# A change to a kernel

A Trainium2 kernel in raw Bass. Each change is traced through the code before it is run; then its result is given, and at the end why.

## The inputs

From the reference program:

~~~python
D_MODEL = 1024
BATCH = 1
SEQ = 256
DEPTH = 2
CTX_LEN = 256
GRID_W = 64
EPS = 1e-6
BR_WIDTH = D_MODEL // 2
N_BRANCH = 3
DA_SUB = 64
DA_VDIM = 2 * DA_SUB
DA_HEADS = BR_WIDTH // DA_VDIM
DA_QK = DA_HEADS * 2 * DA_SUB
BLOCK_Q = 128
ROPE_BASE = 10000.0
ROPE_NF = DA_SUB // 4
HY_WIDTH = BR_WIDTH
HY_SHORT = 3
HY_BANDS = 16
HY_EMB = 1 + 2 * HY_BANDS
HY_HIDDEN = 64
HY_TARGET = 1e-2
HY_FAST_DECAY = 0.3
HY_SLOW_DECAY = 1.5
HY_MIN_DECAY = math.log(HY_TARGET) / HY_SLOW_DECAY
HY_MAX_DECAY = math.log(HY_TARGET) / HY_FAST_DECAY
GM_WIDTH = BR_WIDTH
GM_GROUPS = 8
GM_CHUNK = 128
COL_K = 0
COL_V = COL_K + DA_QK
COL_Q = COL_V + BR_WIDTH
COL_GA = COL_Q + DA_QK
COL_HY = COL_GA + BR_WIDTH
COL_GB = COL_HY + 3 * HY_WIDTH
COL_GM = COL_GB + BR_WIDTH
COL_GC = COL_GM + 2 * GM_WIDTH
COL_MG = COL_GC + BR_WIDTH
COL_END = COL_MG + N_BRANCH * D_MODEL
DEPTH_2 = 1
HEAD_DIM = 64
ROPE_DIM = HEAD_DIM // 4
ROPE_THETA = 500000.0
NORM_EPS = 1e-6
ATTN_SCALE = HEAD_DIM ** -0.5
def setup_inputs(seed=0):
    out = dict(first_inputs(seed))
    for name, value in second_inputs(seed + 1).items():
        if name != "x":
            out[name + "_2"] = value
    return out
def setup_inputs(seed=0):
    import zlib
    import numpy as np
    out = dict(_drawn_inputs(seed))
    spreads = {}
    factors = {'ada_b': 2.77,
     'da_lambda': 6.628,
     'da_subln': 5.5,
     'hy_short_b': 3.892,
     'gm_ln_g': 8.0,
     'gm_ln_b': 8.0,
     'gm_bs': 3.044,
     'nsa_q_gain_2': 6.534,
     'nsa_kc_gain_2': 8.0,
     'nsa_ks_gain_2': 8.0,
     'nsa_kw_gain_2': 8.0,
     'nsa_pe_k_2': 8.0,
     'nsa_pe_v_2': 3.997,
     'moba_q_gain_2': 6.482,
     'moba_k_gain_2': 7.4,
     'g_ple_2': 3.849}
    for name, (base, spread) in spreads.items():
        noise = np.random.default_rng([zlib.crc32(name.encode()), seed]).standard_normal(out[name].shape)
        drawn = base * np.exp(spread * noise) if base else spread * noise
        out[name] = __import__('jax').numpy.asarray(drawn.astype(out[name].dtype))
    for name, factor in factors.items():
        out[name] = (out[name] * factor).astype(out[name].dtype)
    return out
~~~

## The kernel

This version passes the check below. Parts that the changes do not touch are left out, as marked.

~~~python
import math
import numpy as np
import concourse.bass as bass
from concourse import mybir
F32 = mybir.dt.float32
F32R = mybir.dt.float32r
I32 = mybir.dt.int32
ACT = mybir.ActivationFunctionType
ALU = mybir.AluOpType
AXX = mybir.AxisListType.X
P = 128
D = 1024
KT = D // P
TOK = 256
# ... lines 15 to 20 left out
RAW = 4
SPLIT = 4
# ... lines 23 to 35 left out
FRONT = 4 * len(FRONT_ADA)
LANDINGS = 8
# ... lines 38 to 74 left out
        self.t, self.kind, self.l, self.j, self.n, self.use = t, kind, l, j, n, use
def plan():
    tiles, extra, uses = [], {}, 0
# ... lines 78 to 109 left out
        for kind in ("q", "k") if l else ("k", "q"):
# ... lines 111 to 176 left out
    for pair in range(4):
# ... lines 178 to 192 left out
class Kernel:
# ... lines 194 to 198 left out
    def __init__(self, nc, ins, out):
        self.nc, self.ins, self.out = nc, ins, out
        self.tiles, self.extra = plan()
        self.first = {}
        for T in self.tiles:
# ... lines 204 to 206 left out
        M, G = self.M, self.G
# ... lines 208 to 212 left out
    def mark(self, sem, *key):
        self.count[sem] = self.count.get(sem, 0) + 1
        if self.dry:
            assert key not in self.table, key
            self.table[key] = (sem, self.count[sem])
            return None, 1
        assert self.table[key] == (sem, self.count[sem]), key
        return self.sems[sem], 1
    def at(self, *key):
        if self.dry:
            return None, 0
        sem, value = self.table[key]
        return self.sems[sem], value
# ... lines 226 to 255 left out
    def memory(self):
        nc, sb = self.nc, self.sb
        self.G = [nc.alloc_psum_tensor(f"gemm_bank{i}", [P, 512], F32) for i in range(4)]
        self.M = [nc.alloc_psum_tensor(f"misc_bank{i}", [P, 512], F32) for i in range(4)]
        self.raw = sb("raw", [P, RAW, 1024])
        self.whi = sb("whi", [P, SPLIT, 1024], F32R)
        self.wlo = sb("wlo", [P, SPLIT, 1024], F32R)
        self.x = sb("x", [P, KT, ALL])
        at = nc.sbuf_base
# ... lines 265 to 267 left out
        at = nc.sbuf_base
        self.arena = sb("arena", [P, 24, ALL])
        self.arena_r = nc.alloc_sbuf_tensor_at("arena_r", [P, 24, ALL], F32R, offset=at)
        at = nc.sbuf_base
# ... lines 272 to 350 left out
    def hi(self, k, s):
        return self.halves[:, k, s * ALL:s * ALL + TOK]
    def lo(self, k, s):
        return self.halves[:, k, s * ALL + TOK:s * ALL + ALL]
# ... lines 355 to 358 left out
    def three(self, out, w_hi, w_lo, r_hi, r_lo, first, last):
        mm = self.pe.matmul
        mm(out, w_lo, r_hi, start=first, stop=False)
        mm(out, w_hi, r_lo, start=False, stop=False)
        return mm(out, w_hi, r_hi, start=False, stop=last)
    def pe_feature_joined(self, T, bank, hi, lo, begun=None):
# ... lines 365 to 372 left out
    def pe_bank(self, use):
        if use >= 4:
            self.pe.wait_ge(*self.at("evac", use - 4))
        return self.G[use % 4]
    def pe_part(self, T, part):
        s = T.t % SPLIT
        if part == 0:
            self.pe.wait_ge(*self.at("tile_lo", T.t))
# ... lines 381 to 384 left out
        if part == 2:
            m.then_inc(*self.mark("tile_used", "used", T.t))
    def pe_some(self, T, a, b):
        s = T.t % SPLIT
        if a == 0:
            self.pe.wait_ge(*self.at("tile_lo", T.t))
# ... lines 391 to 394 left out
        if b == KT:
            m.then_inc(*self.mark("tile_used", "used", T.t))
            self.pe_next += 1
    def pe_feature(self, T, bank, hi, lo, begun=None, col=0):
# ... lines 399 to 416 left out
    def pe_tile(self, T):
        pe, s = self.pe, T.t % SPLIT
        hi, lo = self.whi[:, s, :], self.wlo[:, s, :]
        lead = T.t == self.first[T.kind, T.l]
        kind, j = T.kind, T.j
        if kind == "ada":
            pe.wait_ge(*self.raw_landed(T.t))
        else:
            pe.wait_ge(*self.at("tile_lo", T.t))
# ... lines 426 to 438 left out
        elif kind == "bgate":
            if j >= 2:
                pe.wait_ge(*self.at("evac", T.use - 2))
            m = self.pe_feature(T, self.G[j % 2], hi, lo)
        elif kind in ("k", "q", "hy", "gu", "gate", "esel", "zc", "head", "wout", "wout2", "pgate"):
            begun = {"k": ("h", T.l), "wout": ("merged", T.l), "zc": ("hn", "g_mix"), "wout2": ("merged", 2), "pgate": ("hn", "g_ple")}.get(kind)
            if kind == "pgate" and j == 3:
                pe.wait_ge(*self.at("rstd", "g_ple"))
            m = self.pe_feature(T, self.pe_bank(T.use), hi, lo, begun if lead else None)
        elif kind in ("v", "gv", "vm", "vsg"):
            ntt, width = T.n // P, 280 if kind == "vsg" else 512
            order = [(i, kk) for i in range(ntt) for kk in range(2)] if j == 3 else [(i, kk) for kk in range(2) for i in range(ntt)]
            for i, kk in order:
                if j == 0 and kk == 0:
                    self.pe_bank(T.use + i)
                k, c = 2 * j + kk, slice(kk * 512, kk * 512 + width)
                if T.l:
                    tk = slice(i % 2 * P, (i % 2 + 1) * P)
                    h_hi, h_lo = self.hi(k, i // 2)[:, tk], self.lo(k, i // 2)[:, tk]
                else:
                    tk = slice(i * P, (i + 1) * P)
                    h_hi, h_lo = self.hhi[:, k, tk], self.hlo[:, k, tk]
                m = self.three(self.G[(T.use + i) % 4][:, 0:width], h_hi, h_lo, hi[:, c], lo[:, c], k == 0, k == KT - 1)
                if k == KT - 1 and i < ntt - 1:
                    m.then_inc(*self.mark("pe_rows", "row_done", T.t, i))
        elif kind == "term":
            br, pair = j
            for o in range(2):
                b = self.pe_bank(T.use + o)
                for k in range(BT):
                    if pair == 0 and o == 0:
                        pe.wait_ge(*self.at("gated", T.l, 4 * br + k))
                    c = slice((o * BT + k) * P, (o * BT + k + 1) * P)
                    m = self.three(b[:, 0:T.n], hi[:, c], lo[:, c], self.arena_r[:, 8 * br + k, 0:T.n], self.arena_r[:, 8 * br + 4 + k, 0:T.n], k == 0, k == BT - 1)
        elif kind == "sel":
            m = self.pe_feature(T, self.M[T.use % 4], hi, lo)
        elif kind == "cmp":
            which, g = j
            if g == 0:
                pe.wait_ge(*self.at("cmp_lo", which))
                self.pe_bank(T.use)
            b = self.G[T.use % 4]
            for q in range(4):
                jj, c = 4 * g + q, slice(q * 256, (q + 1) * 256)
                m = self.three(b[0:2 * NCMP, 0:256], self.cmp_xh[:, jj, :], self.cmp_xl[:, jj, :], hi[:, c], lo[:, c], jj == 0, jj == 15)
        elif kind == "up":
            pair, br = j
            if lead:
                pe.wait_ge(*self.at("evac", T.use - 1))
            for o in range(2):
                b = self.pe_bank(T.use + o)
                for k in range(BT):
                    if lead and o == 0:
                        pe.wait_ge(*self.at("att_lo", k))
                    c = slice((o * BT + k) * P, (o * BT + k + 1) * P)
                    m = self.three(b[:, 0:TOK], hi[:, c], lo[:, c], self.hi(br * BT + k, 1), self.lo(br * BT + k, 1), k == 0, k == BT - 1)
        elif kind == "ffg":
            m = self.pe_feature_joined(T, self.pe_ff_gate(T), hi, lo, ("hn", "g_ffn") if lead else None)
        elif kind == "ffu":
            m = self.pe_feature_joined(T, self.pe_bank(T.use), hi, lo)
        elif kind == "down":
            if j == 0:
                pe.wait_ge(*self.at("evac", self.tiles[T.t - 1].use))
            pe.wait_ge(*self.at("ffn_lo", j))
            for o in range(KT):
                c = slice(o * P, (o + 1) * P)
                pe.matmul(self.out_banks[o][:, :], hi[:, c], self.ah_al[:, j, :], start=(j == 0), stop=False)
                m = pe.matmul(self.out_banks[o][:, 0:TOK], lo[:, c], self.ah[:, j, :], start=False, stop=(j == FT - 1))
        elif kind == "pproj":
            if j == 0:
                pe.wait_ge(*self.at("ple_lo"))
            for o in range(4):
                if j == 0:
                    pe.wait_ge(*self.at("down_r", 4 + o))
                for k in range(2):
                    c = slice((o * 2 + k) * P, (o * 2 + k + 1) * P)
                    t = slice(k * TOK, (k + 1) * TOK)
                    m = self.three(self.M[o][:, j * TOK:(j + 1) * TOK], hi[:, c], lo[:, c], self.ph[:, t], self.pl[:, t], k == 0, k == 1)
        m.then_inc(*self.mark("tile_used", "used", T.t))
    def pe_turn(self, l, g):
# ... lines 519 to 527 left out
        else:
            b = self.pe_bank(self.extra["ada", l, g])
# ... lines 530 to 535 left out
    def ada_bank(self, T):
        return self.M[2] if (T.l, T.j[0]) in ASIDE else self.G[T.use % 4]
    def pe_ff_gate(self, T):
        if T.use >= 4:
            self.pe.wait_ge(*self.at("evac", T.use - 4))
        if T.j == 2:
            self.pe.wait_ge(*self.at("rstd", "g_ffn"))
        return self.M[T.use % 4]
    def pe_sum(self, stage, k, n, first=None, last=None):
        if stage in POOLED:
            if k == KT - 1:
                self.pe_pooled(stage, n)
            return
        first, last = k == 0 if first is None else first, k == KT - 1 if last is None else last
        self.pe.wait_ge(*self.at("sq", stage, k))
        self.pe.matmul(self.sum_bank.get(stage, self.M[0])[:, 0:n], self.c["mean_all"], self.tmp[:, k % 2, 0:n], start=first, stop=last).then_inc(*self.mark("pe_sum", "summed", stage, k))
    def pe_pooled(self, stage, n):
# ... lines 553 to 556 left out
        self.pe.matmul(bank, self.c["mean_all"], self.tmp[:, (KT - 1) % 2, 0:n], start=False, stop=True).then_inc(*self.mark("pe_sum", "summed", stage, KT - 1))
    def first_square(self, s, k):
        return self.arena[:, 12 + k, self.half(s)]
    def pe_first_sum(self, k):
        self.pe.wait_ge(*self.at("sq", "x0", 0, k))
        m = self.pe.matmul(self.M[0][:, self.half(0)], self.c["mean_all"], self.first_square(0, k), start=(k == 0), stop=(k == KT - 1))
        if k == KT - 1:
            m.then_inc(*self.mark("pe_sum", "summed", "x0", 0))
    def pe_first_pooled(self):
# ... lines 566 to 568 left out
        pe.matmul(self.M[0][:, self.half(1)], self.c["mean_all"], self.sq_sum[:, self.half(1)], start=True, stop=True).then_inc(*self.mark("pe_sum", "summed", "x0", 1))
# ... lines 570 to 597 left out
    def spec_bank(self, l, i):
        if l == 0:
            return self.M[i]
        return self.M[1 + i] if i < 3 else self.G[self.extra["spec", 1] % 4]
    def pe_spec(self, l):
# ... lines 603 to 606 left out
        for part in range(2):
            for par in range(2):
                if l and part and par:
                    self.pe_bank(self.extra["spec", 1])
# ... lines 611 to 624 left out
    def pe_quad(self):
        pe, n = self.pe, 0
        tiles = self.tiles[FRONT:FRONT + 4]
        for step, (i, k) in enumerate(QUAD):
            T = tiles[i]
            s, c = T.t % SPLIT, slice(k * P, (k + 1) * P)
            if k == 0:
                pe.wait_ge(*self.at("tile_lo", T.t))
                self.pe_bank(T.use)
# ... lines 634 to 636 left out
            m = self.three(self.G[T.use % 4][:, 0:T.n], self.whi[:, s, c], self.wlo[:, s, c], self.hhi[:, k, 0:T.n], self.hlo[:, k, 0:T.n], k == 0, k == KT - 1)
            if k == KT - 1:
                m.then_inc(*self.mark("tile_used", "used", T.t))
# ... lines 640 to 645 left out
        assert self.pe_next == FRONT
        self.pe_next += 4
    def rows(self, l, g):
        return self.front_rows if (l, g) in self.FRONT_GROUPS else self.late_rows
    def half(self, s):
        return slice(s * TOK, (s + 1) * TOK)
    def pe_cross_sum(self, s, k):
        self.pe.wait_ge(*self.at("sq", ("res", 0, s), k))
        self.pe.matmul(self.M[0][:, self.half(s)], self.c["mean_all"], self.tmp[:, k % 2, self.half(s)], start=(k == 0), stop=(k == KT - 1)).then_inc(*self.mark("pe_sum", "summed", ("res", 0, s), k))
    def pe_cross_queries(self, tiles, last_ada):
        n = 0
        for step, (i, k) in enumerate(QUAD):
            T = tiles[i]
            if k == 0:
                self.pe.wait_ge(*self.at("tile_lo", T.t))
                self.pe_bank(T.use)
# ... lines 662 to 665 left out
            if k == KT - 1:
                m.then_inc(*self.mark("tile_used", "used", T.t))
# ... lines 668 to 671 left out
    def pe_cross_keys(self, T, side, lead):
        if side == 0:
            self.pe.wait_ge(*self.at("tile_lo", T.t))
            self.pe_bank(T.use)
# ... lines 676 to 679 left out
        if side:
            m.then_inc(*self.mark("tile_used", "used", T.t))
    def pe_cross_step(self, T, k, side):
        w, s = slice(k * P, (k + 1) * P), T.t % SPLIT
        return self.three(self.G[T.use % 4][:, self.half(side)], self.whi[:, s, w], self.wlo[:, s, w], self.hi(k, side), self.lo(k, side), k == 0, k == KT - 1)
    def pe_cross(self):
        queries, moving, keys = (self.tiles[self.pe_next + 4 * i:self.pe_next + 4 * i + 4] for i in range(3))
        for k in range(KT):
            self.pe_cross_sum(0, k)
        for T in moving[:3]:
# ... lines 690 to 694 left out
        self.pe_next += 12
# ... lines 696 to 707 left out
    def pe_scores(self, l, u):
        (q_off, k_off, nkeys), h, i = self.units(l)[u]
        pe, q = self.pe, slice(q_off + i * P, q_off + (i + 1) * P)
        if u:
            pe.wait_ge(*self.at("exp", l, u - 1, 1))
        for m in range(2):
            r = slice(m * 64, (m + 1) * 64)
            mm = pe.matmul(self.M[m][:, 0:nkeys], self.Q[r, h, q], self.K[r, h, k_off:k_off + nkeys], start=True, stop=True)
        mm.then_inc(*self.mark("pe_att", "scores", l, u))
    def pe_attention(self, l):
# ... lines 718 to 724 left out
        for u in range(n):
# ... lines 726 to 729 left out
            else:
                T = self.tiles[self.pe_next]
# ... lines 732 to 734 left out
            if l == 0 and u % 2:
                self.pe_next += 1
# ... lines 737 to 749 left out
            if i == 1:
                pe.wait_ge(*self.at("wt", l, u))
                if u == 1:
                    pe.wait_ge(*self.at("evac", self.tiles[self.first["v", l]].use + 3))
# ... lines 754 to 782 left out
    def pe_conv(self, l):
        pe, seqs = self.pe, 1 if l else 2
        hy, ut, freq = self.arena[:, 0:12, :], self.arena[:, 12:16, :], self.freq
# ... lines 786 to 789 left out
        for s in range(seqs):
            for t in range(2):
                b = self.M[(2 * s + t) % 4]
                for c in range(BT):
                    m = pe.transpose(b[:, c * P:(c + 1) * P], hy[:, 4 + c, s * TOK + t:(s + 1) * TOK:2], self.ident)
# ... lines 795 to 797 left out
        for s in range(seqs):
# ... lines 799 to 804 left out
            if s + 1 < seqs:
                self.pe_rows(self.tiles[self.pe_next], 0, 4)
            pe.wait_ge(*self.at("spec", l, s))
            for c in range(BT):
                b, ch = self.M[c], slice(c * P, (c + 1) * P)
# ... lines 810 to 813 left out
            if s + 1 < seqs:
                self.pe_rows(self.tiles[self.pe_next], 4, 8)
    def pe_rows(self, T, a, b):
        s = T.t % SPLIT
        if a == 0:
            self.pe.wait_ge(*self.at("tile_lo", T.t))
        for kk, i in [(kk, i) for kk in range(2) for i in range(4)][a:b]:
            k, c, tk = 2 * T.j + kk, slice(kk * 512, kk * 512 + 512), slice(i * P, (i + 1) * P)
            if k == 0:
                self.pe_bank(T.use + i)
            m = self.three(self.G[(T.use + i) % 4][:, :], self.hhi[:, k, tk], self.hlo[:, k, tk], self.whi[:, s, c], self.wlo[:, s, c], k == 0, k == KT - 1)
        if b == 8:
            m.then_inc(*self.mark("tile_used", "used", T.t))
            self.pe_next += 1
    def pe_gmlp(self, l):
        pe, ntt = self.pe, 2 if l else 4
        vt = self.arena[:, 20:24, :]
        for t in range(ntt):
# ... lines 832 to 838 left out
            for j in range(BT):
                for g in range(2):
                    half = slice(g * 64, g * 64 + 64)
                    m = pe.matmul(self.M[t][half, j * P:(j + 1) * P], vt[:, t, j * P + g * 64:j * P + g * 64 + 64], self.gm_ws[:, 2 * j + g, :], start=True, stop=True, tile_position=(0, g * 64))
            m.then_inc(*self.mark("pe_gmlp", "mix", l, t))
    def pe_block1(self, l):
# ... lines 845 to 859 left out
        for o in range(KT):
# ... lines 861 to 865 left out
            if o:
                self.pe_sum(("out", l), o - 1, n)
# ... lines 868 to 873 left out
        self.pe_sum(("out", l), KT - 1, n)
# ... lines 875 to 880 left out
        for k in range(KT):
            self.pe_sum(("res", l), k, n)
# ... lines 883 to 886 left out
    def pe_heads(self, count):
        for _ in range(count):
            n = self.tiles[self.pe_next].j
# ... lines 890 to 918 left out
    def pe_pair_scores(self, p):
# ... lines 920 to 923 left out
        tiles = ((j, 6), (j, 7), (8 + j, 12 + j))
        for first, second in ((2, 0), (0, 1), (1, 2)) if i else ((0, 0), (1, 1), (2, 2)):
            for ab, kind in ((0, first), (1, second)):
                (qt, kt), r = tiles[kind], slice(ab * 64, ab * 64 + 64)
# ... lines 928 to 947 left out
    def pe_pair_values(self, p):
        i, j = divmod(p, 4)
        pe, mm, bank, n = self.pe, self.pe.matmul, self.pair_banks[p % 2][0], i + 1
        halves = [slice(ab * 64, ab * 64 + 64) for ab in range(2)]
# ... lines 952 to 957 left out
        for kind in range(2):
# ... lines 959 to 967 left out
    def pe_block2(self):
# ... lines 969 to 1016 left out
        self.pe_tiles(1)
        pe.wait_ge(*self.at("evac", self.tiles[self.first["vsg", 2]].use + 1))
        for p in range(8):
            self.pe_tiles(1)
            if p == 0:
                pe.wait_ge(*self.at("spread_mul", 5))
            if p < 7:
                self.pe_pair_scores(p + 1)
            self.pe_pair_turn(p)
            if p == 0:
                self.pe_cmp_weights()
# ... lines 1028 to 1037 stand in the diff
        self.pe_tiles(1)
        for i in range(3):
            self.pe_sum("g_ple", i, TOK)
        self.pe_tiles(1)
        for i in range(3, 7):
            self.pe_sum("g_ple", i, TOK)
        for o in range(4):
            pe.wait_ge(*self.at("down_r", o))
# ... lines 1046 to 1051 stand in the diff
        pe.wait_ge(*self.at("cmp_silu", which))
        for o in range(2):
            m = pe.transpose(b[:, o * 2 * NCMP:(o + 1) * 2 * NCMP], self.cmp_rows[:, o * P:(o + 1) * P], self.ident[0:2 * NCMP, 0:2 * NCMP])
        m.then_inc(*self.mark("pe_cmp", "cmp_turned", which))
    def tensor_program(self):
        pe = self.pe
        self.pe_next = 0
        self.pe_front()
        for l in range(DEPTH):
            self.pe_block1(l)
        self.pe_block2()
        assert self.pe_next == len(self.tiles)
# ... lines 1064 to 1070 left out
    def act_hi(self):
        t, act = self.act_next, self.act
        if t < len(self.tiles) and self.tiles[t].kind != "ada":
            act.wait_ge(*self.raw_landed(t))
            if t >= FRONT + SPLIT:
                held = t - SPLIT
                while held > FRONT + SPLIT and self.tiles[held].kind == "ada":
                    held -= SPLIT
                act.wait_ge(*self.at("used", held))
            act.activation(self.whi[:, t % SPLIT, :], self.raw_tile(t), ACT.Copy).then_inc(*self.mark("tile_hi", "tile_hi", t))
        self.act_next += 1
    def act_tiles(self, n, split=True):
        for _ in range(n):
            if split:
# ... lines 1085 to 1087 left out
    def act_tile(self, T):
        act, kind, l, j, n = self.act, T.kind, T.l, T.j, T.n
        b = self.G[T.use % 4]
        if kind == "ada":
            g, q = j
            if q == 3 and (l, g) not in self.BESIDE:
                act.wait_ge(*self.at("used", T.t))
# ... lines 1095 to 1106 left out
        elif kind in ("k", "q", "zc"):
            act.wait_ge(*self.at("used", T.t))
            dst = {"k": self.K, "q": self.Q}[kind][:, j, 0:n] if kind != "zc" else self.Z[:, 4 + j, :]
            act.activation(dst, b[:, 0:n], ACT.Copy).then_inc(*self.mark("act_evac", "evac", T.use))
        elif kind in ("v", "gv", "vm", "vsg"):
            if j == 3:
                for i in range(n // P):
                    act.wait_ge(*(self.at("row_done", T.t, i) if i < n // P - 1 else self.at("used", T.t)))
                    b = self.G[(T.use + i) % 4]
# ... lines 1116 to 1125 left out
        elif kind == "hy":
            act.wait_ge(*self.at("used", T.t))
            act.activation(self.arena[:, j, 0:n], b[:, 0:n], ACT.Identity, bias=self.sw[l][:, j, 3:4], scale=self.sw[l][:, j, 1:2]).then_inc(*self.mark("act_hy", "hy_mid", l, j))
        elif kind == "gu":
            act.wait_ge(*self.at("used", T.t))
            act.activation(self.Q[:, j, 0:n], b[:, 0:n], ACT.Gelu).then_inc(*self.mark("act_evac", "evac", T.use))
        elif kind == "gate":
            act.wait_ge(*self.at("used", T.t))
# ... lines 1134 to 1139 left out
        elif kind == "esel":
            act.wait_ge(*self.at("used", T.t))
            act.activation(self.kept(j), b[:, 0:n], ACT.Tanh, scale=0.5).then_inc(*self.mark("act_evac", "evac", T.use))
        elif kind == "sel":
            act.wait_ge(*self.at("used", T.t))
# ... lines 1145 to 1151 left out
        elif kind == "wout":
            act.wait_ge(*self.at("used", T.t))
            act.wait_ge(*self.at("mod_gate", l))
            self.act_sq(("out", l), j, n, b[:, 0:n]).then_inc(*self.mark("act_sq", "sq", ("out", l), j))
            for s in range(n // TOK):
                t = slice(s * TOK, (s + 1) * TOK)
                m = act.activation(self.branch_out(j, s), b[:, t], ACT.Identity, bias=self.c["zero"], scale=self.mods[l][:, 16 + j, s:s + 1])
            m.then_inc(*self.mark("act_evac", "evac", T.use))
        elif kind == "head":
            act.wait_ge(*self.at("used", T.t))
# ... lines 1162 to 1166 left out
        elif kind == "cmp" and j[1] == 3:
            act.wait_ge(*self.at("used", T.t))
            act.activation(self.cmp_rows, b[0:2 * NCMP, 0:256], ACT.Tanh, scale=0.5)
            act.activation(self.cmp_lin, b[0:2 * NCMP, 0:256], ACT.Copy).then_inc(*self.mark("act_evac", "evac", T.use))
        elif kind == "bgate":
            act.wait_ge(*self.at("used", T.t))
            act.activation(self.bsel[j], self.G[j % 2][:, 0:TOK], ACT.Tanh, scale=0.5).then_inc(*self.mark("act_evac", "evac", T.use))
        elif kind == "up" and j[1] == 1:
            for o in range(2):
                k = 2 * j[0] + o
                act.wait_ge(*self.at("up_sum", k))
                act.activation(self.hi(k, 0), self.acc2[:, k, :], ACT.Copy, scale=0.5).then_inc(*self.mark("act_half", "up_hi", k))
        elif kind == "wout2":
            if j >= 2:
                act.wait_ge(*self.at("pooled", "g_ffn", max(1, j - 2)))
            act.wait_ge(*self.at("evac", T.use))
            act.activation(self.tmp[:, j % 2, 0:TOK], self.x[:, j, 0:TOK], ACT.Square).then_inc(*self.mark("act_sq", "sq", "g_ffn", j))
            act.activation(self.hi(j, 1), self.x[:, j, 0:TOK], ACT.Copy, scale=self.c["g_ffn"][:, j:j + 1]).then_inc(*self.mark("act_half", "hn_hi", "g_ffn", j))
        elif kind == "ffg":
            if j == 0:
                self.act_root("g_ffn", TOK)
            if j >= 2:
                act.wait_ge(*self.at("ffn_lo", j - 2))
            act.wait_ge(*self.at("used", T.t))
# ... lines 1191 to 1193 left out
        elif kind == "ffu":
            th = self.tmp[:, T.use % 2, TOK:ALL]
            act.wait_ge(*self.at("used", T.t))
# ... lines 1197 to 1202 left out
    def act_beside(self, l, g):
        T = next(T for T in self.tiles if T.kind == "ada" and T.l == l and T.j == (g, 3))
        self.act.wait_ge(*self.at("used", T.t))
# ... lines 1206 to 1233 left out
    def act_front(self):
# ... lines 1235 to 1246 left out
        self.act_tiles(8, split=False)
        for _ in range(AHEAD + FRONT):
            self.act_hi()
    def act_first(self):
        self.act_tiles(1, split=False)
# ... lines 1252 to 1265 left out
    def act_attention(self, l):
# ... lines 1267 to 1270 left out
        for u in range(n):
# ... lines 1272 to 1283 left out
            elif u % 2:
                self.act_tiles(1, split=False)
# ... lines 1286 to 1296 left out
    def act_conv(self, l):
# ... lines 1298 to 1304 left out
        for s in range(seqs):
            for part in range(2):
                act.wait_ge(*self.at("fwd", l, s, part, 1))
                if s:
                    act.wait_ge(*self.at("split", l, s - 1, part))
# ... lines 1310 to 1314 left out
            if l or s + 1 < seqs:
                self.act_tiles(1, split=False)
    def ln_moments(self, ntt):
        return self.stat[:, 20:20 + 2 * ntt].rearrange("p (t v) -> p t v", v=2), self.stat[:, 28:28 + ntt]
    def act_gmlp(self, l):
# ... lines 1320 to 1327 left out
        if l == 0:
            self.act_tiles(1, split=False)
        self.act_tiles(LN_FILL[l][-1] - (l == 0))
    def act_h(self):
        for k in range(KT):
            if k == KT // 2:
                self.act_tiles(8, split=False)
# ... lines 1335 to 1345 left out
    def act_h_sum(self, k):
# ... lines 1347 to 1351 left out
        for s in range(2):
            c = slice(s * TOK, (s + 1) * TOK)
            m = act.activation(t[:, c], self.arena[:, 12 + k, c], ACT.Identity, scale=self.modA[:, k, s:s + 1], bias=self.mods[0][:, k, s:s + 1])
        m.then_inc(*self.mark("act_h", "h_sum", 0, k))
    def act_hn(self, gain):
        for k in range(KT):
            self.act.wait_ge(*self.at("hn_sum", gain, k))
            self.act.activation(self.hi(k, 0), self.tmp[:, (0, 1, 3, 4)[k % 4], 0:TOK], ACT.Copy).then_inc(*self.mark("act_half", "hn_hi", gain, k))
# ... lines 1360 to 1366 left out
    def act_cross_h(self, s):
        for k in range(KT):
            self.act.wait_ge(*self.at("h_sum", 1, s, k))
            self.act.activation(self.hi(k, s), self.tmp[:, (0, 1, 3, 4)[k % 4], self.half(s)], ACT.Identity, bias=self.mods[1][:, k, s:s + 1]).then_inc(*self.mark("act_half", "h_hi", 1, s, k))
            if s == 0 and k == 3:
                self.act_beside(*CROSS_ADA)
    def act_cross(self):
# ... lines 1374 to 1392 left out
        self.act_tiles(4, split=False)
# ... lines 1394 to 1396 left out
    def act_block1(self, l):
        act, n = self.act, TOK if l else ALL
        if l:
            self.act_tiles(1, split=False)
# ... lines 1401 to 1414 left out
        act.wait_ge(*self.at("evac", self.tiles[self.act_done - 1].use))
# ... lines 1416 to 1444 left out
    def act_cmp_turn(self, which):
        use = self.extra["turn", which]
        self.act.wait_ge(*self.at("cmp_turned", which))
        hid, to = self.G[use % 4][:, 0:4 * NCMP].rearrange("p (o n) -> p o n", o=2), self.cmp_hid[:]
# ... lines 1449 to 1472 left out
    def act_block2(self):
# ... lines 1474 to 1479 left out
        act.wait_ge(*self.at("evac", self.tiles[self.act_done - 1].use))
# ... lines 1481 to 1483 left out
        self.act_tiles(1, split=False)
        self.act_hi()
        act.wait_ge(*self.at("used", self.tiles[self.act_done - 1].t))
# ... lines 1487 to 1526 left out
        act.wait_ge(*self.at("used", self.act_done - 1))
        for i in range(2):
            self.act_down_low(i)
        for i, o in enumerate(self.DORDER):
# ... lines 1531 to 1533 left out
            act.activation(self.hi(o, 0), self.x[:, o, 0:TOK], ACT.Copy, scale=self.c["g_ple"][:, o:o + 1]).then_inc(*self.mark("act_half", "hn_hi", "g_ple", o))
# ... lines 1535 to 1560 left out
    def dve_lo(self):
        t, dve = self.dve_next, self.dve
        if t < len(self.tiles) and self.tiles[t].kind != "ada":
            dve.wait_ge(*self.at("tile_hi", t))
            dve.tensor_tensor(self.wlo[:, t % SPLIT, :], self.raw_tile(t), self.whi[:, t % SPLIT, :].bitcast(F32), ALU.subtract).then_inc(*self.mark("tile_lo", "tile_lo", t))
        self.dve_next += 1
    def dve_tiles(self, n, split=True):
        for _ in range(n):
            if split:
                self.dve_lo()
            self.dve_tile(self.tiles[self.dve_done])
            self.dve_done += 1
    def dve_tile(self, T):
        dve, kind, l, j, n = self.dve, T.kind, T.l, T.j, T.n
        b = self.G[T.use % 4]
        if kind == "hy":
# ... lines 1577 to 1581 left out
            dve.scalar_tensor_tensor(o3[:, :, 0:TOK - 1], b3[:, :, 1:TOK], sw[:, j, 2:3], o3[:, :, 0:TOK - 1], ALU.mult, ALU.add).then_inc(*self.mark("dve_evac", "evac", T.use))
# ... lines 1583 to 1588 left out
            dve.scalar_tensor_tensor(self.arena_r[:, slot + 4, 0:n], th, 0.5, self.arena_r[:, slot, 0:n].bitcast(F32), ALU.mult, ALU.subtract).then_inc(*self.mark("dve_evac", "evac", T.use))
            self.also("gated", l, j)
        elif kind == "sel":
            br, pair, o = j
            th, acc = self.tmp[:, T.use % 2, 0:n], self.y[:, 2 * pair + o, 0:n]
            dve.wait_ge(*self.at("sel_tanh", T.use))
            if br == 0:
                dve.scalar_tensor_tensor(acc, th, 1.0, b[:, 0:n], ALU.add, ALU.mult).then_inc(*self.mark("dve_evac", "evac", T.use))
            else:
                self.own(dve.scalar_tensor_tensor(th, th, 1.0, b[:, 0:n], ALU.add, ALU.mult))
                dve.tensor_tensor(acc, acc, th, ALU.add).then_inc(*self.mark("dve_evac", "evac", T.use))
            if br == 2 and 2 * pair + o:
                self.dve_merged(l, 2 * pair + o - 1, n)
        elif kind == "term" and l and 4 * j[0] + j[1] < KEPT_SEL:
            dve.wait_ge(*self.at("used", T.t))
            for o in range(2):
                k = 2 * j[1] + o
                acc, th, term = self.y[:, k, 0:n], self.kept(KT * j[0] + k), self.G[(T.use + o) % 4][:, 0:n]
                if j[0] == 0:
                    dve.scalar_tensor_tensor(acc, th, 1.0, term, ALU.add, ALU.mult).then_inc(*self.mark("dve_evac", "evac", T.use + o))
                else:
                    self.own(dve.scalar_tensor_tensor(th, th, 1.0, term, ALU.add, ALU.mult))
                    dve.tensor_tensor(acc, acc, th, ALU.add).then_inc(*self.mark("dve_evac", "evac", T.use + o))
# ... lines 1612 to 1617 left out
        elif kind == "up":
            pair, br = j
            dve.wait_ge(*self.at("used", T.t))
            for o in range(2):
                k = 2 * pair + o
                dst = self.tmp[:, o, 0:TOK] if br else self.acc2[:, k, :]
                dve.scalar_tensor_tensor(dst, self.bsel[br * 8 + k], 1.0, self.G[(T.use + o) % 4][:, 0:TOK], ALU.add, ALU.mult).then_inc(*self.mark("dve_evac", "evac", T.use + o))
            if br:
                dve.wait_ge(*self.at("evac", T.use + 1))
                for o in range(2):
                    k = 2 * pair + o
                    dve.tensor_tensor(self.acc2[:, k, :], self.acc2[:, k, :], self.tmp[:, o, 0:TOK], ALU.add).then_inc(*self.mark("dve_up", "up_sum", k))
                    dve.wait_ge(*self.at("up_hi", k))
                    dve.scalar_tensor_tensor(self.lo(k, 0), self.acc2[:, k, :], 0.5, self.hi(k, 0).bitcast(F32), ALU.mult, ALU.subtract).then_inc(*self.mark("dve_half", "merged", 2, k))
        elif kind == "wout2":
            dve.wait_ge(*self.at("used", T.t))
            dve.tensor_tensor(self.x[:, j, 0:TOK], self.x[:, j, 0:TOK], b[:, 0:TOK], ALU.add).then_inc(*self.mark("dve_evac", "evac", T.use))
            if j:
                self.dve_half("g_ffn", j - 1, 1)
        elif kind == "ffg":
            if j == 0:
                self.dve_rstd("g_ffn", TOK)
# ... lines 1640 to 1649 left out
            dve.tensor_tensor(up, b[:, 0:TOK], up, ALU.add).then_inc(*self.mark("dve_evac", "evac", T.use))
# ... lines 1651 to 1654 left out
        elif kind == "pgate":
            if j == 0:
                self.dve_rstd("g_ple", TOK)
            dve.wait_ge(*self.at("used", T.t))
            dve.tensor_tensor(self.y[:, j, 0:TOK], b[:, 0:TOK], self.tmp[:, 2, 0:TOK], ALU.mult).then_inc(*self.mark("dve_evac", "evac", T.use))
            if j:
                self.dve_out(j - 1)
    def dve_merged(self, l, k, n):
        self.dve.wait_ge(*self.at("merged_hi", l, k))
        self.dve.scalar_tensor_tensor(self.ml[:, k, 0:n], self.y[:, k, 0:n], 0.5, self.mh[:, k, 0:n].bitcast(F32), ALU.mult, ALU.subtract).then_inc(*self.mark("dve_half", "merged", l, k))
# ... lines 1665 to 1669 left out
    def dve_ffn_lo(self, f):
        th = self.tmp[:, self.tiles[self.first["ffu", 2] + 2 * f].use % 2, TOK:ALL]
        self.dve.wait_ge(*self.at("ffn_hi", f))
        self.dve.scalar_tensor_tensor(self.al[:, f, :], th, 0.5, self.ah[:, f, :].bitcast(F32), ALU.mult, ALU.subtract).then_inc(*self.mark("dve_half", "ffn_lo", f))
    def dve_half(self, gain, k, s):
        self.dve.wait_ge(*self.at("hn_hi", gain, k))
        self.dve.scalar_tensor_tensor(self.lo(k, s), self.x[:, k, 0:TOK], self.c[gain][:, k:k + 1], self.hi(k, s).bitcast(F32), ALU.mult, ALU.subtract).then_inc(*self.mark("dve_half", "hn", gain, k))
    def dve_turned(self, l, g):
        aside = (l, g) in ASIDE
        aside = aside or (l, g) in self.BESIDE
        bank = self.turn_bank(l, g) if aside else self.G[self.extra["ada", l, g] % 4]
# ... lines 1681 to 1752 left out
    def dve_front(self):
# ... lines 1754 to 1763 left out
        self.dve_tiles(FRONT, split=False)
# ... lines 1765 to 1774 left out
    def dve_first(self):
        self.dve_tiles(2, split=False)
# ... lines 1777 to 1793 left out
    def dve_rope(self, l, a, b):
        v = self.dve
        for j in range(a, b):
            ap, rot = (self.K, self.Q)[j // 4][:, j % 4, 0:TOK], self.tmp[:, j % 2, 0:TOK]
            v.wait_ge(*self.at("evac", self.tiles[self.first["kq"[j // 4], l]].use + j % 4))
# ... lines 1799 to 1808 left out
    def dve_weights(self, l, u):
        v, st, units = self.dve, self.stat, self.units(l)
        nkeys, c = units[u][0][2], 10 * (u % 2)
        v.wait_ge(*self.at("exp", l, u, 1))
        self.own(v.reciprocal(st[:, c + 6:c + 8], st[:, c + 4:c + 6]))
        v.tensor_tensor(st[:, c + 7:c + 8], st[:, c + 7:c + 8], self.lam_e[l][:, 3:4], ALU.mult)
        self.own(v.tensor_scalar(self.tmp[:, 0, 0:nkeys], self.tmp[:, 0, 0:nkeys], st[:, c + 6:c + 7], None, ALU.mult))
        if u:
            v.wait_ge(*self.at("w_turned", l, u - 1))
        v.scalar_tensor_tensor(self.tmp[:, 2, 0:nkeys], self.tmp[:, 1, 0:nkeys], st[:, c + 7:c + 8], self.tmp[:, 0, 0:nkeys], ALU.mult, ALU.add).then_inc(*self.mark("dve_att", "weights", l, u))
    def dve_attention(self, l):
        v, st, units = self.dve, self.stat, self.units(l)
# ... lines 1821 to 1829 stand in the diff
            if u + 1 < n:
                self.dve_maxima(l, u + 1)
            if l:
                self.dve_lo()
                if u + 1 < n:
                    self.dve_weights(l, u + 1)
                self.dve_tiles(1, split=False)
            elif u % 2:
                self.dve_lo()
                self.dve_lo()
            elif u:
                self.dve_tiles(2, split=False)
                self.dve_tiles(1)
            if l == 0 and u in (4, 8, 12):
                self.dve_turned(*self.LATE_ADA[u // 4 - 1])
                if u == 8:
                    self.dve_mod_gate(0)
        if l == 0:
            self.dve_tiles(2, split=False)
            self.dve_tiles(2)
            self.dve_turned(*self.LATE_ADA[3])
        if l:
            self.dve_tiles(1)
        nt = TOK if l else ALL
# ... lines 1854 to 1861 stand in the diff
    def dve_conv(self, l):
        v, seqs = self.dve, 1 if l else 2
        n = seqs * TOK
        hy, freq, t = self.arena[:, 0:12, :], self.freq, self.tmp[:, 0:2, :]
        yre, yim = hy[:, 8:10, :], hy[:, 10:12, :]
        v.wait_ge(*self.at("evac", self.tiles[self.first["hy", l] + 11].use))
        for c in range(BT):
            v.tensor_tensor(hy[:, 4 + c, 0:n], hy[:, 4 + c, 0:n], hy[:, 8 + c, 0:n], ALU.mult).then_inc(*self.mark("dve_conv", "x1v", l, c))
        self.dve_tiles(2)
        self.dve_lo()
        v.wait_ge(*self.at("kern", l, 1))
        for s in range(seqs):
            if s:
                v.wait_ge(*self.at("inv", l, s - 1, BT - 1))
            for part in range(2):
                even, odd = self.M[2 * part][:, :], self.odd[:, part, :]
                v.wait_ge(*self.at("fwd", l, s, part, 0))
                v.wait_ge(*self.at("odd", l, s, part))
                v.tensor_tensor(freq[:, 2 * part, :], even, odd, ALU.add)
# ... lines 1881 to 1884 left out
                m.then_inc(*self.mark("dve_conv", "split", l, s, part))
# ... lines 1886 to 1888 left out
            v.wait_ge(*self.at("split", l, s, 0))
            v.tensor_tensor(yre, re, self.kre, ALU.mult)
            v.wait_ge(*self.at("split", l, s, 1))
# ... lines 1892 to 1901 left out
            v.tensor_tensor(freq[:, 3, :], yim[:, 0, :], yim[:, 1, :], ALU.add).then_inc(*self.mark("dve_conv", "spec", l, s))
            self.dve_tiles(2)
            o = slice(s * TOK, (s + 1) * TOK)
            for c in range(BT):
# ... lines 1906 to 1910 left out
                v.tensor_tensor(yb, yb, hy[:, c, o], ALU.mult).then_inc(*self.mark("dve_conv", "conv_y", l, s, c))
# ... lines 1912 to 1918 left out
    def dve_gmlp(self, l):
        v, st, ntt, early = self.dve, self.stat, 2 if l else 4, 1 if l else 2
        moments, roots = self.ln_moments(ntt)
        for t in range(ntt):
            v.wait_ge(*self.at("evac", self.tiles[self.first["gv", l]].use + t))
# ... lines 1924 to 1933 left out
        for _ in range(early):
            self.dve_lo()
        for t in range(ntt):
# ... lines 1937 to 1939 left out
            else:
                self.dve_tiles(early, split=False)
# ... lines 1942 to 1944 left out
            r, tm = slice(t * P, (t + 1) * P), self.tmp[:, 0, :]
# ... lines 1946 to 1962 left out
    def dve_mod_half(self, part):
        v, mod = self.dve, self.mods[0]
        half = slice(4 * part, 4 * part + 4)
# ... lines 1966 to 1981 left out
    def dve_h_sum(self, k):
# ... lines 1983 to 1985 left out
        for s in range(2):
            c = slice(s * TOK, (s + 1) * TOK)
# ... lines 1988 to 1993 left out
    def dve_h(self):
        v = self.dve
        self.dve_h_sum(0)
        self.dve_lo()
# ... lines 1998 to 2000 left out
        self.dve_lo()
        self.dve_h_lo(2)
        self.dve_lo()
        self.dve_h_lo(3)
        self.dve_lo()
# ... lines 2006 to 2020 left out
    def dve_hn(self, gain):
        v, slots = self.dve, (0, 1, 3, 4)
        self.dve_rstd({"g_mix": ("res", 1)}.get(gain, gain), TOK)
        for k in range(KT + 1):
# ... lines 2025 to 2027 left out
            if k:
                q = k - 1
                v.wait_ge(*self.at("hn_hi", gain, q))
                v.tensor_tensor(self.lo(q, 0), self.tmp[:, slots[q % 4], 0:TOK], self.hi(q, 0).bitcast(F32), ALU.subtract).then_inc(*self.mark("dve_half", "hn", gain, q))
# ... lines 2032 to 2041 left out
    def dve_cross_h(self, s):
        v, c, mod = self.dve, self.half(s), self.mods[1]
        for k in range(KT + 1):
            if k < KT:
                v.scalar_tensor_tensor(self.tmp[:, (0, 1, 3, 4)[k % 4], c], self.x[:, k, c], self.modA[:, k, s:s + 1], self.tmp[:, 2, c], ALU.mult, ALU.mult).then_inc(*self.mark("dve_h", "h_sum", 1, s, k))
            if k:
                q = k - 1
                v.wait_ge(*self.at("h_hi", 1, s, q))
                v.scalar_tensor_tensor(self.lo(q, s), self.tmp[:, (0, 1, 3, 4)[q % 4], c], mod[:, q, s:s + 1], self.hi(q, s).bitcast(F32), ALU.add, ALU.subtract).then_inc(*self.mark("dve_half", "h", 1, s, q))
    def dve_cross(self):
        self.dve_lo()
# ... lines 2053 to 2056 left out
        self.dve_lo()
# ... lines 2058 to 2063 left out
        for _ in range(8):
            self.dve_lo()
# ... lines 2066 to 2068 left out
    def dve_block1(self, l):
        v, n = self.dve, TOK if l else ALL
        if l:
            self.dve_tiles(10, split=False)
# ... lines 2073 to 2089 left out
        self.dve_tiles(1, split=False)
# ... lines 2091 to 2119 left out
    def dve_compress(self, which):
        v, pe_t = self.dve, self.c[f"pe_{which}"]
        v.wait_ge(*self.at("cmp_pair", which))
        for g in range(2):
            for half in range(2):
                jj = slice(8 * half, 8 * half + 8)
# ... lines 2126 to 2183 left out
    def dve_pair_lo(self, p):
        j = p - 4
        self.dve.wait_ge(*self.at("att_hi", j))
        self.dve.scalar_tensor_tensor(self.halves[:, j:j + 5:4, ALL + TOK:2 * ALL], self.Y[:, :, j, :], 1.0, self.halves[:, j:j + 5:4, ALL:ALL + TOK].bitcast(F32), ALU.mult, ALU.subtract).then_inc(*self.mark("dve_half", "att_lo", j))
    def dve_gates(self):
        v, gates = self.dve, self.gates
        v.wait_ge(*self.at("evac", self.tiles[self.first["vsg", 2]].use + 1))
# ... lines 2191 to 2198 left out
    def dve_block2(self):
# ... lines 2200 to 2230 left out
        for g in range(2):
            r = slice(64 * g, 64 * g + 64)
# ... lines 2233 to 2254 left out
        self.own(v.tensor_scalar(total, total, 1e-30, None, ALU.max))
        v.reciprocal(total, total)
        self.dve_gates()
        for p in range(8):
            self.dve_pair_weights(p)
            if p == 0:
                self.dve_cmp_weights()
            if p < 7:
                self.dve_pair_maxima(p + 1)
            self.dve_tiles(1)
# ... lines 2265 to 2272 stand in the diff
        self.dve_half("g_ffn", KT - 1, 1)
        self.dve_tiles(2 * FT)
        self.dve_ffn_lo(FT - 1)
        v.wait_ge(*self.at("ple_hi"))
        v.scalar_tensor_tensor(self.pl, self.ple, 1.0, self.ph.bitcast(F32), ALU.mult, ALU.subtract).then_inc(*self.mark("dve_half", "ple_lo"))
        self.dve_tiles(FT)
        v.wait_ge(*self.at("used", self.dve_done - 1))
        for i in range(KT + 1):
            if i == 4:
                self.dve_tiles(1)
# ... lines 2283 to 2319 left out
    def gpsimd_program(self):
        pool, ins = self.pool, self.ins
        for l in range(DEPTH):
# ... lines 2323 to 2334 left out
            if l == 0:
                pool.wait_ge(*self.at("merged", 0, KT - 1))
# ... lines 2337 to 2343 left out
        self.pool_sums("g_ffn", TOK)
# ... lines 2345 to 2347 left out
    def sync_program(self):
# ... lines 2349 to 2351 left out
        first, second = FRONT - LANDINGS, FRONT + RAW
        for t in [*range(first), *range(FRONT, second), *range(first, FRONT), *range(second, len(self.tiles))]:
            if first <= t < FRONT:
                sp.wait_ge(*self.at("used", t - LANDINGS))
            elif t >= second:
                sp.wait_ge(*self.at("used" if self.tiles[t - RAW].kind == "ada" else "tile_lo", t - RAW))
# ... lines 2358 to 2391 left out
def _layout(i):
    tiles = []
    def merged(l, ws, gates):
        for br, (w, g) in enumerate(zip(ws, gates)):
            b, s = _columns(w), _columns(g)
            for pair in range(4):
                tiles.append(np.concatenate([b[2 * pair], b[2 * pair + 1]], axis=1)[None])
                if l == 0 or 4 * br + pair >= KEPT_SEL:
                    tiles.append(s[2 * pair:2 * pair + 2])
    def ada(l, a, b):
        tiles.append(i["ada_w"][l].reshape(4, 2, P, 6, BR).transpose(3, 0, 2, 1, 4)[a:b].reshape(-1, P, 1024))
    for l in range(DEPTH):
# ... lines 2404 to 2412 left out
        hy = _columns(w[:, 2048:3584])
        if l == 0:
            tiles.append(hy[0:2])
            for m in range(2, 10):
# ... lines 2417 to 2419 left out
                tiles[at] = np.concatenate([hy[m:m + 1], tiles[at][2 * (m % 2):2 * (m % 2) + 2]])
            tiles.append(hy[10:])
        else:
            tiles.append(hy)
# ... lines 2424 to 2438 left out
        merged(l, list(i["w_branch"][l]), [w[:, 5632 + b * D:5632 + (b + 1) * D] for b in range(3)])
# ... lines 2440 to 2465 left out
    tiles.append(np.stack(ups, axis=1).reshape(8, P, 1024))
# ... lines 2467 to 2469 left out
    tiles.append(np.stack([g, u], axis=1).reshape(2 * FT, P, D))
# ... lines 2471 to 2492 left out
    for n in ("g_mix", "g_ffn", "g_ple"):
# ... lines 2494 to 2537 left out
        packed, at = np.zeros((P, sum(c for _, _, c in parts)), f), 0
# ... lines 2539 to 2554 left out
~~~

## The check

Each version is built for the chip and then run in the instruction-level simulator with its race detector on. The run must end, and the outputs must be finite and agree with the reference within bounds. A version can fail by a data race, a semaphore race, a deadlock, NaN or inf, wrong values, a read of memory that it has not written, or a refusal by the build. The simulator fills memory that was never written with NaN and refuses most reads of bytes that still belong to an earlier tile.

## Change 1, to the kernel above

~~~diff
--- before.py
+++ after.py
@@ -1028,10 +1028,10 @@
             self.pe_tiles(1)
             self.pe_pair_values(p)
         self.pe_tiles(8)
-        for o in range(KT):
+        self.pe_out_pair()
+        for o in range(2, KT):
             self.pe_tiles(1)
-            if o:
-                self.pe_sum("g_ffn", o - 1, TOK)
+            self.pe_sum("g_ffn", o - 1, TOK)
         self.pe_tiles(1)
         self.pe_sum("g_ffn", KT - 1, TOK)
         self.pe_tiles(2 * FT - 1 + FT)
@@ -1046,6 +1046,21 @@
         self.pe_tiles(1)
         self.pe_sum("g_ple", 7, TOK)
         self.pe_tiles(KT - 1)
+    def pe_out_pair(self):
+        pair = self.tiles[self.pe_next:self.pe_next + 2]
+        for a, b in ((0, 6), (6, KT)):
+            for T in pair:
+                s = T.t % SPLIT
+                if a == 0:
+                    self.pe.wait_ge(*self.at("tile_lo", T.t))
+                    self.pe_bank(T.use)
+                for k in range(a, b):
+                    c = slice(k * P, (k + 1) * P)
+                    self.pe.wait_ge(*self.at("merged", 2, k))
+                    m = self.three(self.G[T.use % 4][:, 0:TOK], self.whi[:, s, c], self.wlo[:, s, c], self.hi(k, 0), self.lo(k, 0), k == 0, k == KT - 1)
+                if b == KT:
+                    m.then_inc(*self.mark("tile_used", "used", T.t))
+        self.pe_next += 2
     def pe_cmp_turn(self, which):
         pe = self.pe
         b = self.pe_bank(self.extra["turn", which])
@@ -1821,9 +1836,11 @@
         n = len(units)
         v.wait_ge(*self.at("lam", l))
         self.dve_maxima(l, 0)
-        self.dve_tiles(1)
+        self.dve_lo()
+        self.dve_weights(l, 0)
+        self.dve_tiles(1, split=False)
         for u in range(n):
-            if u == 0 or l == 0:
+            if u and l == 0:
                 self.dve_weights(l, u)
             if l:
                 self.dve_tiles(FILL[0][u])
@@ -1854,8 +1871,10 @@
         v.wait_ge(*self.at("head_root", l))
         r = self.tmp[:, 2, 0:P]
         v.reciprocal(r, r).then_inc(*self.mark("dve_att", "head_r", l))
-        self.dve_tiles(1)
+        self.dve_lo()
         for h in range(HEADS):
+            if h == 2:
+                self.dve_tiles(1, split=False)
             yh = self.y[:, h, 0:nt]
             v.wait_ge(*self.at("head_spread", l, h))
             v.scalar_tensor_tensor(yh, yh, self.subg[l][:], self.M[1 + h % 2][:, 0:nt], ALU.mult, ALU.mult).then_inc(*self.mark("dve_att", "head_out", l, h))
@@ -2265,8 +2284,9 @@
             if p > 4:
                 self.dve_pair_lo(p - 1)
             self.dve_pair_values(p)
+            if p == 7:
+                self.dve_pair_lo(7)
             self.dve_tiles(1)
-        self.dve_pair_lo(7)
         v.wait_ge(*self.at("evac", self.tiles[self.dve_done - 1].use))
         self.dve_tiles(8)
         self.dve_tiles(KT)
~~~

### Trace

1. The diff, hunk by hunk.
 - `pe_block2`: the first two `wout2` tiles go through `pe_out_pair()`. The loop becomes `range(2, KT)` with an unconditional `pe_sum("g_ffn", o - 1, TOK)`.
 - New `pe_out_pair`: two accumulation groups in banks `G[T.use % 4]`, run over k 0..5 for both tiles, then 6..7 for both. It waits on `tile_lo`, `evac` and `("merged", 2, k)`, marks `used`, and adds 2 to `pe_next`.
 - `dve_attention`, opening: `dve_tiles(1)` is split into `dve_lo()`, `dve_weights(l, 0)`, `dve_tiles(1, split=False)`. The loop guard becomes `if u and l == 0`.
 - `dve_attention`, heads: the split stays ahead of the head loop, and the tile moves to `h == 2`.
 - `dve_block2`: `dve_pair_lo(7)` moves from after the loop to between `dve_pair_values(7)` and the last `dve_tiles(1)`.

2. `pe_sum`. The old loop called it for k = 0..6, then KT-1 = 7 after one more tile. The new loop calls it for o-1 = 1..6, then 7. Is the lost k = 0 a missing partial sum or a missing `summed` mark? `pe_sum` returns without issuing anything when `stage in POOLED` and k is not 7. The definition of `POOLED` is left out, but the `wout2` branch of `act_tile` waits `self.at("pooled", "g_ffn", max(1, j - 2))`, and the Pool program calls `self.pool_sums("g_ffn", TOK)`. The squares of this stage are therefore gathered by Pool, and the k = 0 call emitted nothing. Dropping it drops no instruction.

3. Tile count in `pe_block2`. The pair takes tiles 0 and 1, and o = 2..7 takes six more, eight in all. `pe_next` gains 2 inside the helper. The mark order on `tile_used` is tile 0, then tile 1, since the second (a, b) pass walks `pair` in order. Other engines wait on `used` through the table, so the values agree.

4. Operands of the pair. Stationary is `self.whi[:, s, c]` and `self.wlo[:, s, c]`, 128 columns. Moving is `self.hi(k, 0)` and `self.lo(k, 0)`, 256 columns. Who writes those? ACT writes `self.hi(k, 0)` with `up_hi`. DVE writes `self.lo(k, 0)` and marks `("merged", 2, k)` after `wait_ge(*self.at("up_hi", k))`. One wait on `merged` covers both halves. The helper waits for each k in each tile, more than the old lead-only wait. These are the names and types that `pe_feature`'s begun key `("merged", 2)` pointed at.

5. PSUM in the pair. Let U be the first `wout2` use. The last two `up` tiles took U-4, U-3 and U-2, U-1, since each takes `T.use + o`. `pe_bank(U)` waits evac U-4, and `pe_bank(U+1)` waits evac U-3. The two groups are then open in adjacent banks modulo 4. The Trainium skill's PSUM page says a first matmul clears written bits over the bank holding its output and only that bank, so the start of tile 1 leaves tile 0's partial sum alone. Tile 0 resumes at k = 6 with `start=False` and adds. Stop falls at k = 7 in each. DVE reads the bank only after `used`, marked on the k = 7 matmul of that tile.

6. Can the pair deadlock? PE now needs `tile_lo` of tile t0+1 before it can mark `used` t0. DVE waits `used` t0 in `dve_tile(t0)`. The splits run ahead of the tiles (ACT issues `AHEAD` extra `act_hi` in the front), so with a lead of at least one, `dve_lo` of t0+1 is issued before `dve_tile(t0)`. The value of `AHEAD` is left out. With four slots, ACT's `act_hi(t)` waits `used` t-4. For t0+1 that is t0-3, an `up` tile already issued by PE. Its raw load waits `tile_lo` t0-3. No cycle is seen.

7. Do k = 6, 7 of `merged` depend on something PE has yet to issue? They come from `up` pair 3, whose tiles are t0-2 and t0-1, both issued earlier on PE. DVE and ACT finish them with `up_sum` and `up_hi`, neither waiting on `wout2`. The DVE wait on `used` t0 comes after them in DVE order.

8. Overwrites near the pair. ACT's `wout2` for j = 0 writes `hi(0, 1)`, which `up` read, and `tmp[:, 0, 0:TOK]`, which `up` on DVE used. It waits `evac` of use U, which follows `used` t0 and the DVE `up` work. `hi(k, 0)` is not rewritten until `g_ple`, behind the later tiles.

9. Attention opening. Weights called, by layer: for l = 0, u = 0 ahead, then 1.. in the loop. For l = 1, u = 0 ahead, then u+1 from the body's `self.dve_weights(l, u + 1)`. Each runs once and in order, so the `weights` marks keep their sequence. Could `exp(l, 0, 1)` now wait for the tile that follows it on DVE? Its direct inputs are scores 0 and maxima 0, both earlier. `pe_scores(l, 0)` has no wait on a later evac. ACT's lines before the first exp are left out, but printed branches such as `hy`, `k` and `gu` wait on `used`, not on DVE's evac of the same tile. The split, which PE needs, still precedes the weights. For l = 1 this order already appears in the body: `dve_lo`, `dve_weights`, `dve_tiles(1, split=False)`.

10. Data around that move. `dve_weights` writes `tmp` 0 and 2 and `st`. `own` covers the reciprocal and the scaling. The printed `hy` line on DVE touches the arena and `sw`, not `tmp`. The exact tile kind there is not printed.

11. Head loop. The tile used to precede head_out 0, so PE and ACT must be able to supply it without any head_out. At `h == 2` those supplies are still available. The reverse question is whether `head_spread` 0 or 1 needs this tile's evac. With four G banks one late tile blocks only a use four later, and the spreads land in `M[1 + h % 2]`. The PE lines are left out, and nothing printed forms the cycle.

12. `dve_pair_lo(7)`. j = 3, and it reads `Y[:, :, 3, :]` straight after `dve_pair_values(7)`. The Trainium skill's VectorE page warns that the drain does not protect a same-engine read after write. The protection is `wait_ge(*self.at("att_hi", j))`: ACT forms that half from Y, so its mark follows the completed write provided ACT waits for Y. That ACT line is left out.

13. Does that wait hold up what `att_hi` 3 needs? What is now behind it is one `dve_lo` for a tile ahead and one `dve_tile`. PE has already issued tile p = 7 before `pe_pair_values(7)`. The last `bgate` has its evac from ACT, and no printed DVE branch handles that kind. The old code also placed `pair_lo(7)` before `dve_tiles(8)`, and PE's `up` tile waits `att_lo`, which now arrives sooner.

14. Weighing. No certain fault appears. The riskiest new accesses are the interleaved groups, closed by separate banks with `self.pe_bank(T.use)` and by the per-k `merged` waits. The remaining doubt is a wait cycle through the left-out ACT or PE lines in attention and heads. The forecast is a pass.

Verdict before the run: it passes the check (chance of passing: 82 in 100).

### Result

The version failed with a data race.

~~~text
RaceCondition: Single-core race (core 0)
READ(arena) without proper synchronization with prior op WRITE(arena) which is DVE instruction #290, but this READ is only synchronized with DVE instructions through #289.
Prior Instruction I-11891 : DVE TensorScalarPtr wait:S[dve_own]>=104 out=[dt.float32@arena_set+5632:[[12288, 128], [256, 2], [1, 255]]] in=[dt.float32@gemm_bank3_set+1:[[512, 128], [256, 2], [1, 255]], dt.float32@const_b_set+434:[[1658, 128], [1, 1]], dt.float32@arena_set+5632:[[12288, 128], [256, 2], [1, 255]]] op0=AluOpType.mult reverse0=False op1=AluOpType.add reverse1=False apply_transpose=False is_tensor_scalar_addr=False is_scalar_tensor_tensor=True is_tensor_tensor_scan=False negate_second_output=False  update:S[dve_evac]++1
Current Instruction I-11900 : DVE TensorTensor out=[dt.float32@arena_set+3584:[[12288, 128], [1, 512]]] in=[dt.float32@arena_set+3584:[[12288, 128], [1, 512]], dt.float32@arena_set+5632:[[12288, 128], [1, 512]]] op=AluOpType.mult  update:S[dve_conv]++1
~~~

## Trying a fix

The read is `dve_conv`'s x1v product for c = 3, layer 0: 3584 and 5632 divided by 512 give arena slots 7 and 11. Write #290 is the last `scalar_tensor_tensor` of hy tile j = 11; its own `dve_own` wait orders only #289. `dve_conv` waits on the tile at `first["hy", l] + 11`, but layer 0's layout puts hy 2 to 9 each before two ada tiles, so that index is likely hy 5. The race itself shows hy 11 is not covered. Before the change this tile preceded all heads, and a later `head_spread` wait likely ordered it through an earlier head_out. Moving it to `h == 2` lost that cover. The wait can name hy 11 itself, which keeps the move. No other printed line adds an offset to `first["hy", l]`.

~~~diff
--- before.py
+++ after.py
@@ -1884,5 +1884,6 @@
         hy, freq, t = self.arena[:, 0:12, :], self.freq, self.tmp[:, 0:2, :]
         yre, yim = hy[:, 8:10, :], hy[:, 10:12, :]
-        v.wait_ge(*self.at("evac", self.tiles[self.first["hy", l] + 11].use))
+        last_hy = next(T for T in self.tiles if T.kind == "hy" and T.l == l and T.j == 11)
+        v.wait_ge(*self.at("evac", last_hy.use))
         for c in range(BT):
             v.tensor_tensor(hy[:, 4 + c, 0:n], hy[:, 4 + c, 0:n], hy[:, 8 + c, 0:n], ALU.mult).then_inc(*self.mark("dve_conv", "x1v", l, c))
~~~

The new wait counts the `dve_evac` increment on write #290, so all four products follow it. That increment stands earlier in DVE's own order and needs nothing later, so no wait cycle or changed mark count arises. Layer 1 is likely to resolve to the same tile as before. The remaining risk is a second lost ordering in the moved attention weights, the head tile or the `wout2` pair, hidden because the run stopped here. Chance of passing: 82 in 100.

The patched version passed the check.

The run confirms that the wait on hy 11 is enough for the check; nothing ran on a chip. It cures the fault for the check and gives up no part of the change. It puts all four products behind the last write of hy 11, though only the one at c = 3 reads slot 11. "hy 2 to 9 each before two ada tiles" is partly a guess: the printed `_layout` joins each to two tiles whose kind is not printed.

## Why change 1 failed

The rule is that a DVE read of what DVE itself wrote needs an explicit drain between the two, or a wait that is ordered after that write, either by counting it or a later DVE op, or through another engine that waited for one. The message reports that this read was ordered only through #289. The passing kernel was likely protected because spreads 2 and 3 reuse `self.M[1 + h % 2]`, so PE must await head_out 0 and 1. The Trainium skill's VectorE page measured staleness that vanished with one intervening op. Two head_out and three x1v ops intervene here, so a chip is likely unharmed.

On a chip. Only the checker objects to this; by the code and the pages no harm to the result on a chip follows (not run).

The trace in hindsight. Step 11 went wrong. It treated the move to `if h == 2: self.dve_tiles(1, split=False)` only as a deadlock question, and never asked which tile moves or who next reads its output. Step 10 had noted that the hy branch touches the arena, yet no step visited `dve_conv`, whose first loop reads `hy[:, 8 + c, 0:n]`.

That left untested whether the wait on `self.first["hy", l] + 11` covers hy 11. The interleaving in `_layout` speaks against it. The DVE calls fit this without proving it: assuming 16 units, attention drains 1 + 7 × 3 + 4 = 26 tiles before the moved one, and the kinds of those tiles are not printed.

The bank expression then hinted that, in the head loop, only head_out 0 and 1 fed back to later DVE waits. Step 14 therefore ranked the wrong risks.

To carry over. When a tile's work moves later on one engine, find the next same-engine reader of its output and check that some wait or explicit drain before the read is ordered after that tile's last write, directly or through another engine; an index such as first + 11 names another tile once tiles of other kinds are interleaved.
